# A change to a kernel

A Trainium2 kernel in Tile. Each change is traced through the code before it is run; then its result is given, and at the end why.

## The inputs

From the reference program:

~~~python
D_MODEL = 1024
BATCH = 1
SEQ = 256
DEPTH = 1
CHUNK = 64
RET_HEADS = 4
RET_HEAD_DIM = D_MODEL // 8
RET_WIDTH = RET_HEADS * RET_HEAD_DIM
POOL_WINDOWS = (2, 4, 8, 16)
POOL_GROUPS = len(POOL_WINDOWS)
POOL_GROUP_DIM = D_MODEL // 8
POOL_WIDTH = POOL_GROUPS * POOL_GROUP_DIM
MIX_WIDTH = RET_WIDTH + POOL_WIDTH
IN_WIDTH = 4 * RET_WIDTH + POOL_WIDTH
D_FF = ((8 * D_MODEL // 3 + 127) // 128) * 128
CONV_WIDTH = 3
ROPE_BASE = 10000.0
LN_EPS = 1e-5
RMS_EPS = 1e-6
DEEPNORM_ALPHA = (2.0 * DEPTH) ** 0.25
DEEPNORM_BETA = (8.0 * DEPTH) ** -0.25
Q_BLOCK = 128
HG_HEADS = 8
HG_DK = 128
HG_DV = D_MODEL // HG_HEADS
HG_KW = HG_HEADS * HG_DK
HG_VW = HG_HEADS * HG_DV
FOX_HEADS = 8
FOX_DH = 128
FOX_W = FOX_HEADS * FOX_DH
MEM_LEN = 256
MEM_HEADS = 4
MEM_DH = D_MODEL // MEM_HEADS
D_FF_2 = 2816
N_BRANCH = 2
EPS = 1e-6
IN_SPLITS = [HG_KW, HG_KW, HG_VW, HG_VW, FOX_W, FOX_W, FOX_W, FOX_HEADS, N_BRANCH * D_MODEL]
IN_COLS = sum(IN_SPLITS)
def setup_inputs(seed=0):
    out = dict(first_inputs(seed))
    for name, value in second_inputs(seed + 1).items():
        if name != "x":
            out[name + "_2"] = value
    return out
def setup_inputs(seed=0):
    import zlib
    import numpy as np
    out = dict(_drawn_inputs(seed))
    spreads = {}
    factors = {'conv_b': 8.0, 'b_gate_2': 8.0, 'ffn2_pre_g_2': 3.106, 'ffn2_post_g_2': 4.236}
    for name, (base, spread) in spreads.items():
        noise = np.random.default_rng([zlib.crc32(name.encode()), seed]).standard_normal(out[name].shape)
        drawn = base * np.exp(spread * noise) if base else spread * noise
        out[name] = __import__('jax').numpy.asarray(drawn.astype(out[name].dtype))
    for name, factor in factors.items():
        out[name] = (out[name] * factor).astype(out[name].dtype)
    return out
~~~

## The kernel

This version passes the check below. Parts that the changes do not touch are left out, as marked.

~~~python
from contextlib import ExitStack
import concourse.bass as bass
import concourse.tile as tile
from concourse import mybir
from concourse._compat import with_exitstack
F32 = mybir.dt.float32
F32R = mybir.dt.float32r
U8 = mybir.dt.uint8
AF = mybir.ActivationFunctionType
ALU = mybir.AluOpType
MULT, ADD, SUB, MIN, MAX = ALU.mult, ALU.add, ALU.subtract, ALU.min, ALU.max
D = 1024
T = 256
KD = 8
NFF = 22
LN_EPS = 1e-5
RMS_EPS = 1e-6
ALPHA = 2.0 ** 0.25
RING = 8
RAW = 11
SLOTS = 52
WAITX = 6
WARM = 9
XP = 4
COLS = [
    ("pool_scale", 4), ("ln1_g", 8), ("ln1_b", 8), ("conv_w0", 22), ("conv_w1", 22), ("conv_w2", 22),
    ("conv_b", 22), ("ln2_g", 8), ("ln2_b", 8), ("f1_pre", 8), ("f1_post", 8), ("mix_pre", 8),
    ("lb0", 8), ("lb1", 8), ("hg_g", 8), ("b_gate", 16), ("mix_post", 8), ("mem_pre", 8),
    ("mem_kv", 8), ("mem_post", 8), ("f2_pre", 8), ("f2_post", 8), ("fox_b", 1),
]
ROWS = ["ln1_g", "ln1_b", "ln2_g", "ln2_b", "f1_post", "mix_post", "mem_post", "f2_post"]
COL = {}
_n = 0
for _name, _w in COLS:
    COL[_name] = _n
    _n += _w
NCOL = _n
TAB = [("fmask", 256), ("ident", 128), ("sel", 8)]
TAB1 = [("ropeC", 256), ("ropeS", 256), ("dt", 1024), ("win", 1536)]
TOFF = {}
_n = 0
for _name, _w in TAB:
    TOFF[_name] = (_n, _w)
    _n += _w
NTAB = _n
for _name, _w in TAB1:
    TOFF[_name] = (_n, _w)
    _n += _w
NTAB1 = _n
LEVELS = (0, 1, 2, 4, 8, 16)
MOFF = [0, 128, 192, 256, 320, 384, 448]
FILLS = {'ln1': (8, 5, 5, 5, 2), 'ln2': (4, 4, 4, 4, 16), 'mix': (18, 4, 4, 4, 2), 'mq': (18, 4, 4, 4, 2)}
PIECES = {"p": 4, "v": 4, "q": 4, "k": 4, "g": 4, "wo1": 8, "mk": 8, "mv": 8, "ia": 8, "fa": 8, "qa": 8, "vb": 8,
          "kb": 8, "qb": 8, "gt": 16, "brb": 8, "ga": 8, "bra": 8, "wo2": 8, "mq": 8, "mo": 8}
for _i, _name in enumerate(("val", "up", "up")):
    PIECES.update({f"gate{_i}": NFF, f"{_name}{_i}": NFF, f"down{_i}": NFF})
NP = sum(PIECES.values())
class Stream:
    def __init__(self, nc, w, raw_p, ring_p):
        self.nc, self.w, self.raw_p, self.ring_p = nc, w, raw_p, ring_p
        self.raw = {}
        self.parts = {}
        self.n_dma = self.n_hi = self.n_split = self.n_take = self.n_done = 0
        self.order, self.count = [], {}
    def dma(self):
        t = self.raw_p.tile([128, 1024], F32, tag="w", name="raw")
        self.nc.sync.dma_start(out=t, in_=self.w[self.n_dma])
        self.raw[self.n_dma] = t
        self.n_dma += 1
    def _hi(self):
        if self.n_hi == self.n_dma:
            self.prefetch()
        hi = self.ring_p.tile([128, 1024], F32R, tag="hi", name="whi")
        self.nc.scalar.copy(out=hi, in_=self.raw[self.n_hi])
        self.parts[self.n_hi] = hi
        self.n_hi += 1
    def _lo(self):
        i = self.n_split
        if self.n_hi <= i:
            self._hi()
        lo = self.raw_p.tile([128, 1024], F32R, tag="w", name="wlo")
        self.nc.vector.tensor_sub(out=lo, in0=self.raw.pop(i), in1=self.parts[i])
        self.parts[i] = (self.parts[i], lo)
        self.n_split += 1
        self.prefetch()
    def prefetch(self):
        while self.n_dma < min(NP, self.n_done + RAW - 1):
            self.dma()
    def take(self, name):
        i = self.n_take
        while self.n_split <= i:
            self._lo()
        self.n_take += 1
        n = self.count[name] = self.count.get(name, 0) + 1
        self.order.append((name, n - 1))
        return self.parts.pop(i)
    def done(self, n=1):
        self.n_done += n
    def pump(self, lag=1, most=None):
        if most is None:
            most = 1 if self.n_hi - self.n_take >= RING - 2 else 2
        while most and self.n_hi < min(NP, self.n_done - lag + RING):
            self._hi()
            most -= 1
        self.flush(1)
    def flush(self, keep=0):
        while self.n_split < self.n_hi - keep:
            self._lo()
@with_exitstack
def tile_model(ctx: ExitStack, tc: tile.TileContext, w, xT, xt, memT, memt, cols, rows, tabs, masks, wpool, wfb, out):
    nc = tc.nc
    PE, ACT, DVE = nc.tensor, nc.scalar, nc.vector
    const = ctx.enter_context(tc.tile_pool(name="const", bufs=1))
    raw_p = ctx.enter_context(tc.tile_pool(name="raw", bufs=RAW))
    ring_p = ctx.enter_context(tc.tile_pool(name="ring", bufs=RING))
    act_p = ctx.enter_context(tc.tile_pool(name="act", bufs=SLOTS))
    t1_p = ctx.enter_context(tc.tile_pool(name="t1", bufs=10))
    sm_p = ctx.enter_context(tc.tile_pool(name="sm", bufs=8))
    acc_p = ctx.enter_context(tc.tile_pool(name="acc", bufs=5, space=bass.MemoryType.PSUM))
    att_p = ctx.enter_context(tc.tile_pool(name="att", bufs=2, space=bass.MemoryType.PSUM))
    st_p = ctx.enter_context(tc.tile_pool(name="st", bufs=1, space=bass.MemoryType.PSUM))
    ctx.enter_context(tc.manual_schedule())
    def slot(name, dt=F32, shape=(128, 2, 256)):
        return act_p.tile(list(shape), dt, tag="u2", name=name)
    def t1(name="t1", dt=F32):
        return t1_p.tile([128, 256], dt, tag="t1", name=name)
    def small(name, n=2):
        return sm_p.tile([128, n], F32, tag="sm", name=name)
    def acc():
        return acc_p.tile([128, 512], F32, tag="acc", name="acc")
    def att():
        return att_p.tile([128, 512], F32, tag="att", name="att")
    class Act:
        def __init__(self, name, n, dt=F32, lazy=True):
            self.name, self.dt, self.t = name, dt, [None] * ((n + 1) // 2)
        def __getitem__(self, k):
            if self.t[k // 2] is None:
                self.t[k // 2] = slot(f"{self.name}{k // 2}", self.dt)
            return self.t[k // 2][:, k % 2, :]
        def pair(self, k):
            self[2 * k]
            return self.t[k]
    class HL:
        def __init__(self, name, n):
            self.h, self.l = Act(name + "h", n, F32R), Act(name + "l", n, F32R)
        def __getitem__(self, k):
            return self.h[k], self.l[k]
    c_sb = const.tile([128, NCOL], F32, name="c_sb")
    tab = const.tile([128, NTAB], F32, name="tab")
    mk_sb = const.tile([128, MOFF[-1]], U8, name="mk_sb")
    wpool_sb = slot("wpool", shape=(128, 512))
    rope_sb = slot("rope")
    dt_sb = [slot(f"dt{i}") for i in range(2)]
    win_sb = [slot(f"win{i}", shape=(128, 512)) for i in range(3)]
    wfb_sb = const.tile([128, 64], F32, name="wfb_sb")
    ones = const.tile([128, 1], F32, name="ones")
    eps = const.tile([128, 4], F32, name="eps")
    dummy = const.tile([128, 1], F32, name="dummy")
    sel = const.tile([40, 8], F32R, name="sel")
    onerow = const.tile([8, 256], F32, name="onerow")
    lb = const.tile([128, 2, 8], F32, name="lb")
    a_buf = [const.tile([128, 3, 2, 128], F32, name=f"a_buf{i}") for i in range(2)]
    def col(name, i):
        return c_sb[:, COL[name] + i:COL[name] + i + 1]
    def tb(name):
        a, n = TOFF[name]
        return tab[:, a:a + n]
    ident = tb("ident")
    EPS_LN, EPS_RMS, EPS_HALF = eps[:, 0:1], eps[:, 1:2], eps[:, 2:3]
    ws = Stream(nc, w, raw_p, ring_p)
    def mm3(out, wp, ws_, xp, start, stop):
        wh, wl = ws_(wp[0]), ws_(wp[1])
        PE.matmul(out=out, lhsT=wh, rhs=xp[0], start=start, stop=False)
        PE.matmul(out=out, lhsT=wh, rhs=xp[1], start=False, stop=False)
        PE.matmul(out=out, lhsT=wl, rhs=xp[0], start=False, stop=stop)
    def mm3i(out, xp, xs, wp, ws_, start, stop):
        xh, xl = xs(xp[0]), xs(xp[1])
        wh, wl = ws_(wp[0]), ws_(wp[1])
        PE.matmul(out=out, lhsT=xh, rhs=wh, start=start, stop=False)
        PE.matmul(out=out, lhsT=xh, rhs=wl, start=False, stop=False)
        PE.matmul(out=out, lhsT=xl, rhs=wh, start=False, stop=stop)
    def ksl(k):
        return lambda t: t[:, k * 128:(k + 1) * 128]
    def tok(a):
        return slice(a * 128, (a + 1) * 128)
    def project(name, hl, ps=None):
        wp = ws.take(name)
        ps = ps if ps is not None else acc()[:, 0:256]
        for k in range(KD):
            mm3(ps, wp, ksl(k), hl[k], k == 0, k == KD - 1)
        ws.done()
        return ps
    def project_i(name, hl, before_k=None, after=None):
        ps = [acc(), acc()]
        for p in range(4):
            if before_k:
                before_k(2 * p)
                before_k(2 * p + 1)
            wp = ws.take(name)
            for kk in range(2):
                k = 2 * p + kk
                for a in range(2):
                    mm3i(ps[a], hl[k], lambda t: t[:, tok(a)], wp, lambda t: t[:, kk * 512:(kk + 1) * 512],
                         k == 0, k == KD - 1)
            ws.done()
            if after:
                after()
            elif not before_k and p < 3:
                step()
        return ps
    def wave(names, hl, before_k=None, order=range(KD), K=KD):
        wps = [ws.take(n) for n in names]
        pss = [acc() for _ in names]
        order = list(order)
        for j, k in enumerate(order):
            if before_k:
                before_k(k)
            for wp, ps in zip(wps, pss):
                mm3(ps[:, 0:256], wp, ksl(k), hl[k], j == 0, j == K - 1)
        ws.done(len(names))
        return [ps[:, 0:256] for ps in pss]
    def project_t(name, hl, K, evac, late, order=None, before=None):
        n = K // 2
        for half in range(2):
            ps = [acc(), acc()]
            def part(p, wp, a):
                for kk in range(2):
                    k = 2 * (order[p] if order else p) + kk
                    mm3i(ps[a], hl[k], lambda t: t[:, tok(a)], wp, lambda t: t[:, kk * 512:(kk + 1) * 512],
                         p + kk == 0, 2 * p + kk == K - 1)
            m = n - late * half
            for p in range(m):
                if before and half == 0:
                    before(p)
                wp = ws.take(name)
                for a in range(2):
                    part(p, wp, a)
                ws.done()
                ws.pump()
            wps = [ws.take(name) for _ in range(m, n)]
            ws.flush()
            for a in range(2):
                for p, wp in enumerate(wps, m):
                    part(p, wp, a)
                evac(half, a, ps[a])
            ws.done(n - m)
    bg, bg2 = [], []
    def run_bg(q):
        if q:
            g = q.pop(0)
            try:
                next(g)
                q.insert(min(len(q), 1), g)
            except StopIteration:
                pass
    def tick(n=1):
        for q in (bg, bg2):
            for _ in range(n):
                run_bg(q)
    def step(n=1):
        ws.pump()
        tick(n)
    def drain_bg():
        while bg or bg2:
            tick()
    def tok_sum(st, c, parts):
        for a in range(2):
            for j, p in enumerate(parts):
                PE.matmul(out=st[:, c + a:c + a + 1], lhsT=p[:, tok(a)], rhs=ones, start=j == 0,
                          stop=j == len(parts) - 1)
    def bcast(out, v):
        for a in range(2):
            PE.matmul(out=out[:, tok(a)], lhsT=v[:, a:a + 1].to_broadcast([128, 128]), rhs=ident, start=True,
                      stop=True)
    def rstd_tok(st, c, scale, eps_ap, name, n=2):
        r = small(name, n)
        ACT.activation(out=r, in_=st[:, c:c + n], func=AF.Sqrt, scale=scale, bias=eps_ap)
        DVE.reciprocal(out=r, in_=r)
        return r
    class Presum:
        def __init__(self, n, name):
            self.s, self.first, self.pend, self.name = None, None, None, name
        def add(self, a):
            if self.first is None:
                self.first = a
                return
            if self.pend is not None:
                if self.s is None:
                    self.s = t1(self.name)
                    DVE.tensor_add(out=self.s, in0=self.first, in1=self.pend)
                else:
                    DVE.tensor_add(out=self.s, in0=self.s, in1=self.pend)
            self.pend = a
        def parts(self):
            return [self.s, self.pend]
    behind = []
    def catch_up():
        while behind:
            behind.pop(0)()
    def hilo(hl, k, src):
        ACT.copy(out=hl.h[k], in_=src)
        behind.append(lambda: DVE.tensor_sub(out=hl.l[k], in0=src, in1=hl.h[k]))
    def square_sum(src, to):
        junk = slot("sq", shape=(128, 512))
        ACT.activation(out=junk, in_=src, func=AF.Square, accum_out=to)
    class Rstd:
        def __init__(self, scale=1.0 / D, eps_ap=EPS_RMS):
            self.scale, self.eps, self.ss, self.r = scale, eps_ap, small("ss", 4), small("rstd")
        def add(self, h, a, src):
            i, r = 2 * a + h, self.r[:, a:a + 1]
            square_sum(src, self.ss[:, i:i + 1])
            if h == 0:
                DVE.tensor_scalar(out=r, in0=self.ss[:, i:i + 1], scalar1=self.scale, scalar2=self.eps, op0=MULT, op1=ADD)
            else:
                ACT.activation(out=r, in_=self.ss[:, i:i + 1], func=AF.Sqrt, scale=self.scale, bias=r)
                DVE.reciprocal(out=r, in_=r)
            return r
    def row_pair(name):
        t = [slot(f"{name}{h}", shape=(128, 512)) for h in range(2)]
        for h in range(2):
            i = ROWS.index(name)
            nc.gpsimd.dma_start(out=t[h], in_=rows[i, h * 512:(h + 1) * 512].partition_broadcast(128))
        return t
    def turn(src, j, fills):
        ps = att() if j < 2 or fills else (st_p.tile([128, 512], F32, tag="st", name="st") if j == 2 else acc())
        for kk in range(2):
            for a in range(2):
                PE.transpose(ps[:, kk * 256 + a * 128:kk * 256 + (a + 1) * 128],
                             src[a, j // 2][:, tok((2 * j + kk) % 4)], ident)
        return [ps[:, 0:256], ps[:, 256:512]]
    def turns(src, make, fills, then=None):
        for j in range(4):
            if fills:
                fill(fills[j])
            for kk, v in enumerate(turn(src, j, fills)):
                make(2 * j + kk, v)
            if fills:
                ws.pump(1, 1)
                ws.flush()
        if fills:
            fill(fills[4])
        fill_late()
        ws.pump(1, 1)
        ws.flush()
        if then:
            then()
        ws.pump(1, 3)
        ws.flush()
    memhl = HL("mem", 8)
    mem_k = Act("mk", 8)
    mem_v = [[slot(f"mv{g}", shape=(128, 512)) for g in range(2)] for _ in range(0)]
    mem_vt = {}
    memR = {}
    filler = {"g": None}
    lazy = []
    nmk = [0]
    nmv = [0]
    def fill_gen():
        for i in range(12):
            ps = acc()
            if i < 8:
                f = nmk[0]
                nmk[0] += 1
                wp = ws.take("mk")
                for k in range(KD):
                    mm3(ps[:, 0:256], wp, ksl(k), memhl[k], k == 0, k == KD - 1)
                    if k == 4:
                        fill_late()
                    if k < KD - 1:
                        yield
                ws.done()
                def late(ps=ps, f=f):
                    ACT.copy(out=mem_k[f], in_=ps[:, 0:256])
                    lazy.append(lambda: DVE.tensor_mul(out=mem_k[f], in0=mem_k[f], in1=memR["bc"]))
            else:
                c = nmv[0]
                nmv[0] += 1
                wps = [ws.take("mv"), ws.take("mv")]
                for a in range(2):
                    for k in range(KD):
                        mm3i(ps[:, a * 256:(a + 1) * 256], memhl[k], lambda t: t[:, tok(a)], wps[k // 4],
                             lambda t: t[:, (k % 4) * 256:(k % 4 + 1) * 256], k == 0, k == KD - 1)
                        if a == 0 and k == 4:
                            fill_late()
                        if a == 0 or k < KD - 1:
                            yield
                ws.done(2)
                def late(ps=ps, c=c):
                    vt = mem_vt[c] = slot(f"mv{c}")
                    for b in range(2):
                        ACT.mul(vt[:, b, :], ps[:, b * 256:(b + 1) * 256], memR["tok"][:, b:b + 1])
            filler["late"] = late
            yield
        yield
        yield
        fill_late()
    def fill_late():
        late = filler.pop("late", None)
        if late:
            late()
    filler["g"] = fill_gen()
    def fill(n):
        g = filler["g"]
        while g is not None and n:
            try:
                next(g)
            except StopIteration:
                filler["g"] = g = None
            n -= 1
    x = Act("x", 8)
    for j in range(4):
        nc.sync.dma_start(out=x.pair(j), in_=xT[:, j * 512:(j + 1) * 512])
        ws.dma()
    X = {}
    ws.prefetch()
    nc.gpsimd.tensor_copy(out=eps[:, 3:4], in_=x[WAITX][:, 0:1])
    nc.gpsimd.dma_start(out=c_sb, in_=cols)
    nc.gpsimd.dma_start(out=rope_sb, in_=tabs[:, NTAB:NTAB + 512])
    for i in range(2):
        nc.gpsimd.dma_start(out=dt_sb[i], in_=tabs[:, NTAB + 512 * (i + 1):NTAB + 512 * (i + 2)])
    for i in range(3):
        nc.gpsimd.dma_start(out=win_sb[i], in_=tabs[:, NTAB + 512 * (i + 3):NTAB + 512 * (i + 4)])
    nc.gpsimd.dma_start(out=tab, in_=tabs[:, 0:NTAB])
    nc.gpsimd.dma_start(out=wpool_sb, in_=wpool)
    DVE.memset(ones, 1.0)
    DVE.memset(eps[:, 0:1], LN_EPS)
    DVE.memset(eps[:, 1:2], RMS_EPS)
    DVE.memset(eps[:, 2:3], 4.0 * RMS_EPS)
    DVE.memset(dummy, 1.0)
    nc.gpsimd.memset(onerow, 1.0)
    for i in range(2):
        nc.gpsimd.memset(a_buf[i], 0.0)
    def preload(func):
        ACT.activation(out=dummy, in_=ones, func=func)
    warm = const.tile([128, 512], F32R, name="warm")
    DVE.memset(warm.bitcast(F32), 0.0)
    wps = att()
    for _ in range(WARM):
        PE.matmul(out=wps, lhsT=warm[:, 0:128], rhs=warm, start=True, stop=True)
    hl = HL("x0", 8)
    n_x = [0]
    def x_parts():
        j = n_x[0]
        if j < 4:
            ACT.copy(out=hl.h.pair(j), in_=x.pair(j))
            DVE.tensor_sub(out=hl.l.pair(j), in0=x.pair(j), in1=hl.h.pair(j))
        n_x[0] += 1
        ws.pump(1, 1 if j < XP else 2)
    x_parts()
    pps = project_i("p", hl, after=x_parts)
    p_sb = [slot(f"p{a}", shape=(128, 512)) for a in range(2)]
    for a in range(2):
        ACT.copy(out=p_sb[a], in_=pps[a])
    ws.pump()
    vps = project_i("v", hl)
    v_sb = [slot(f"v{a}", shape=(128, 512)) for a in range(2)]
    for a in range(2):
        ACT.copy(out=v_sb[a], in_=vps[a])
    ws.pump()
    mixin = HL("mix", 8)
    ret = Act("ret", 4)
    sg = Act("sg", 4)
    rsq = {}
    ret_done = []
    def rope(ps, out):
        sw = slot("sw")
        for p0, p1 in ((0, 64), (64, 0)):
            ACT.copy(out=sw[p0:p0 + 64], in_=ps[p1:p1 + 64])
        cs, sn = (rope_sb[:, i:i + 1, :].to_broadcast([128, 2, 256]) for i in range(2))
        DVE.tensor_mul(out=out, in0=ps, in1=cs)
        DVE.tensor_mul(out=sw, in0=sw, in1=sn)
        DVE.tensor_add(out=out, in0=out, in1=sw)
    def retention(h, qk):
        dt = dt_sb[h // 2][:, h % 2, :]
        sc = att()
        PE.matmul(out=sc[:, 0:256], lhsT=qk[:, 1, 0:128], rhs=qk[:, 0, :], start=True, stop=True)
        PE.matmul(out=sc[:, 256:384], lhsT=qk[:, 1, 128:256], rhs=qk[:, 0, 128:256], start=True, stop=True)
        s = slot("rs", shape=(128, 512))
        DVE.tensor_mul(out=s[:, 0:256], in0=sc[:, 0:256], in1=dt)
        DVE.tensor_mul(out=s[:, 256:384], in0=sc[:, 256:384], in1=dt[:, 0:128])
        yield
        o = att()
        hs = slice(h * 128, (h + 1) * 128)
        PE.matmul(out=o[:, 0:256], lhsT=v_sb[0][:, hs], rhs=s[:, 0:256], start=True, stop=False)
        PE.matmul(out=o[:, 128:256], lhsT=v_sb[1][:, hs], rhs=s[:, 256:384], start=False, stop=True)
        ACT.copy(out=ret[h], in_=o[:, 0:256])
        sq = t1("rsq")
        ACT.square(out=sq, in_=o[:, 0:256])
        yield
        st = st_p.tile([128, 512], F32, tag="st", name="st")
        tok_sum(st, 0, [sq])
        r = rstd_tok(st, 0, 1.0 / 128.0, EPS_RMS, "rr")
        yield
        st = st_p.tile([128, 512], F32, tag="st", name="st")
        bcast(st[:, 256:512], r)
        DVE.tensor_mul(out=ret[h], in0=ret[h], in1=st[:, 256:512])
        ret_done.append(h)
    mem_in = Act("memin", 8)
    mem_tok = [slot(f"memt{i}", shape=(128, 512)) for i in range(4)]
    for j in range(4):
        nc.gpsimd.dma_start(out=mem_in.pair(j), in_=memT[:, j * 512:(j + 1) * 512])
    for j in range(4):
# ... lines 503 to 511 left out
    mem_ss = const.tile([128, 4], F32, name="mem_ss")
    def mem_prep():
        for k in range(8):
            g = col("mem_kv", k)
            ACT.mul(memhl.h[k], mem_in[k], g)
            if k % 2:
                j = k // 2
                ACT.activation(out=mem_tok[j], in_=mem_tok[j], func=AF.Square, accum_out=mem_ss[:, j:j + 1])
                yield
            DVE.scalar_tensor_tensor(out=memhl.l[k], in0=mem_in[k], scalar=g, in1=memhl.h[k], op0=MULT, op1=SUB)
    def mem_scale():
        r = const.tile([128, 2], F32, name="memRt")
        DVE.tensor_add(out=r, in0=mem_ss[:, 0:4:2], in1=mem_ss[:, 1:4:2])
        ACT.activation(out=r, in_=r, func=AF.Sqrt, scale=1.0 / D, bias=EPS_RMS)
        DVE.reciprocal(out=r, in_=r)
        memR["tok"] = r
    def mem_bcast():
        st = st_p.tile([128, 512], F32, tag="st", name="st")
        bcast(st[:, 0:256], memR["tok"])
        memR["bc"] = const.tile([128, 256], F32, name="memRb")
        ACT.copy(out=memR["bc"], in_=st[:, 0:256])
# ... lines 533 to 547 left out
        DVE.scalar_tensor_tensor(out=mixin.l[4 + gi], in0=y[:, 0:256], scalar=sc, in1=mixin.h[4 + gi],
                                 op0=MULT, op1=SUB)
    for gi in range(4):
        bg2.append(pool_group(gi))
    bg2.append(mem_prep())
    for h in range(4):
        qk = slot(f"qk{h}")
        ps = acc()
        for i, n in enumerate(("q", "k")):
            project(n, hl, ps[:, i * 256:(i + 1) * 256])
            if i == 0:
                step()
        rope(ps.rearrange("p (i t) -> p i t", i=2), qk)
        step()
        bg.append(retention(h, qk))
    gps = [acc(), acc()]
    for h in range(4):
        project("g", hl, gps[h // 2][:, (h % 2) * 256:(h % 2 + 1) * 256])
        step(2)
    drain_bg()
    preload(AF.Silu)
    for j in range(2):
        ACT.activation(out=sg.pair(j), in_=gps[j].rearrange("p (h t) -> p h t", h=2), func=AF.Silu)
    for j in range(2):
        DVE.tensor_mul(out=ret.pair(j), in0=ret.pair(j), in1=sg.pair(j))
        ACT.copy(out=mixin.h.pair(j), in_=ret.pair(j))
        DVE.tensor_sub(out=mixin.l.pair(j), in0=ret.pair(j), in1=mixin.h.pair(j))
    class Ln:
        def __init__(self, name):
            self.z, self.st = {}, small("lnst", 4 * 6)
            self.rows = row_pair(name + "_g"), row_pair(name + "_b")
        def evac(self, h, a, ps):
            z = self.z[a, h] = slot("z", shape=(128, 512))
            DVE.scalar_tensor_tensor(out=z, in0=X[a, h], scalar=ALPHA, in1=ps, op0=MULT, op1=ADD)
            i = 2 * a + h
            DVE.bn_stats(out=self.st[:, 6 * i:6 * i + 6], in_=z)
            if h:
                mv, r = small("lnmv"), small("lnr")
                DVE.bn_aggr(out=mv, in_=self.st[:, 12 * a:12 * a + 12])
                ACT.activation(out=r[:, 0:1], in_=mv[:, 1:2], func=AF.Sqrt, scale=1.0, bias=EPS_LN)
                DVE.reciprocal(out=r[:, 0:1], in_=r[:, 0:1])
                DVE.scalar_tensor_tensor(out=r[:, 1:2], in0=mv[:, 0:1], scalar=-1.0, in1=r[:, 0:1], op0=MULT, op1=MULT)
                for hh in range(2):
                    z = self.z[a, hh]
                    if a:
                        DVE.tensor_scalar(out=z, in0=z, scalar1=r[:, 0:1], scalar2=r[:, 1:2], op0=MULT, op1=ADD)
                    else:
                        ACT.activation(out=z, in_=z, func=AF.Identity, scale=r[:, 0:1], bias=r[:, 1:2])
        def to_x(self, a, h):
            DVE.tensor_mul(out=X[a, h], in0=self.z[a, h], in1=self.rows[0][h])
            DVE.tensor_add(out=X[a, h], in0=X[a, h], in1=self.rows[1][h])
    def affine_parts(hl, k, v, g, b):
        z = t1("hz")
        ACT.activation(out=z, in_=v, func=AF.Identity, scale=g, bias=b)
        ACT.copy(out=hl.h[k], in_=z)
        DVE.tensor_sub(out=hl.l[k], in0=z, in1=hl.h[k])
    preload(AF.Sqrt)
    mem_scale()
    ln = Ln("ln1")
    project_t("wo1", mixin, KD, ln.evac, 2, order=[2, 3, 0, 1])
    hl = HL("h", 8)
    turns(ln.z, lambda k, v: affine_parts(hl, k, v, col("ln1_g", k), col("ln1_b", k)), FILLS["ln1"])
    preload(AF.Silu)
    for a in range(2):
        for h in range(2):
            lazy.append(lambda a=a, h=h, ln=ln: ln.to_x(a, h))
    hid = HL("hid0", NFF)
    def conv_gate(f, pg):
        h = t1("ch")
        ACT.activation(out=h, in_=pg, func=AF.Identity, scale=col("conv_w2", f), bias=col("conv_b", f))
        catch_up()
        DVE.scalar_tensor_tensor(out=h[:, 1:256], in0=pg[:, 0:255], scalar=col("conv_w1", f), in1=h[:, 1:256],
                                 op0=MULT, op1=ADD)
        DVE.scalar_tensor_tensor(out=h[:, 2:256], in0=pg[:, 0:254], scalar=col("conv_w0", f), in1=h[:, 2:256],
                                 op0=MULT, op1=ADD)
        ACT.activation(out=h, in_=h, func=AF.Silu)
        return h
    def conv_val(f, h, pv):
        DVE.tensor_mul(out=h, in0=h, in1=pv)
        hilo(hid, f, h)
        ws.pump()
        if f == 4:
            mem_bcast()
        if f > 4 and lazy:
            lazy.pop(0)()
    pss = wave(["gate0", "val0"], hl)
    conv_val(0, conv_gate(0, pss[0]), pss[1])
    for f in range(1, NFF):
        h = conv_gate(f, project("gate0", hl))
        ws.pump()
        conv_val(f, h, project("val0", hl))
    lb_t = [small(f"lb{i}", 8) for i in range(3)]
    def lb_make():
        l0, l1 = c_sb[:, COL["lb0"]:COL["lb0"] + 8], c_sb[:, COL["lb1"]:COL["lb1"] + 8]
        m, e0, e1 = lb_t
        DVE.tensor_max(m, l0, l1)
        DVE.tensor_sub(out=e0, in0=l0, in1=m)
        DVE.tensor_sub(out=e1, in0=l1, in1=m)
        ACT.activation(out=e0, in_=e0, func=AF.Exp)
        ACT.activation(out=e1, in_=e1, func=AF.Exp)
        DVE.tensor_add(out=m, in0=e0, in1=e1)
        DVE.reciprocal(out=m, in_=m)
        DVE.tensor_mul(out=lb[:, 0, :], in0=e0, in1=m)
        DVE.tensor_scalar(out=lb[:, 1, :], in0=lb[:, 0, :], scalar1=-1.0, scalar2=1.0, op0=MULT, op1=ADD)
    lb_make()
    preload(AF.Sqrt)
    ln = Ln("ln2")
    gb = const.tile([128, 2, 8], F32, name="gb")
    for i, n in enumerate(("ln2_g", "ln2_b")):
        DVE.tensor_mul(out=gb[:, i, :], in0=c_sb[:, COL[n]:COL[n] + 8], in1=c_sb[:, COL["f1_pre"]:COL["f1_pre"] + 8])
    catch_up()
    project_t("down0", hid, NFF, ln.evac, 3)
    class Post:
        def __init__(self, name, half=False):
            self.rows, self.f = row_pair(name), {}
            self.rf, self.rx = Rstd(4.0 / D, EPS_HALF) if half else Rstd(), Rstd()
        def evac(self, h, a, ps):
            f = self.f[a, h] = slot("f", shape=(128, 512))
            r = self.rf.add(h, a, ps)
            DVE.tensor_mul(out=f, in0=ps, in1=self.rows[h])
            if h:
                for hh in range(2):
                    DVE.scalar_tensor_tensor(out=X[a, hh], in0=self.f[a, hh], scalar=r, in1=X[a, hh], op0=MULT, op1=ADD)
                self.after(a)
        def after(self, a):
            pass
        def sums(self):
            for h in range(2):
                for a in range(2):
                    self.rx.add(h, a, X[a, h])
    class PostN(Post):
        def __init__(self, name, half=False):
            super().__init__(name, half)
            self.xn = {}
        def after(self, a):
            for h in range(2):
                r = self.rx.add(h, a, X[a, h])
            for h in range(2):
                z = self.xn[a, h] = slot("xn", shape=(128, 512))
                DVE.tensor_scalar_mul(out=z, in0=X[a, h], scalar1=r)
    def scaled_parts(hl, k, v, g):
        ACT.mul(hl.h[k], v, g)
        DVE.scalar_tensor_tensor(out=hl.l[k], in0=v, scalar=g, in1=hl.h[k], op0=MULT, op1=SUB)
    def row_of(r):
        st = st_p.tile([128, 512], F32, tag="st", name="st")
        bcast(st[:, 0:256], r)
        return st[:, 0:256]
    def to_sbuf(row):
        b = t1_p.tile([128, 256], F32, tag="rbc", name="rbc", bufs=2)
        ACT.copy(out=b, in_=row)
        return b
    def swiglu(names, hl, rx):
        hid = HL("hid", NFF)
        gate, up = names
        pss = wave([gate, up] * 2, hl)
        r = row_of(rx.r)
        preload(AF.Silu)
        r = to_sbuf(r)
        def gate_evac(pg):
            catch_up()
            g = t1("sw_g")
            DVE.tensor_mul(out=g, in0=pg, in1=r)
            ACT.activation(out=g, in_=g, func=AF.Silu)
            return g
        def up_evac(f, g, pu):
            u = t1("sw_u")
            DVE.tensor_mul(out=u, in0=pu, in1=r)
            DVE.tensor_mul(out=u, in0=u, in1=g)
            hilo(hid, f, u)
            ws.pump()
            if f > 4 and lazy:
                lazy.pop(0)()
        pg = project(gate, hl)
        for f in range(2):
            g = gate_evac(pss[2 * f])
            ws.pump(1, 1)
            up_evac(f, g, pss[2 * f + 1])
        g = gate_evac(pg)
        ws.pump()
        up_evac(2, g, project(up, hl))
        for f in range(3, NFF):
            g = gate_evac(project(gate, hl))
            ws.pump()
            up_evac(f, g, project(up, hl))
        catch_up()
        return hid
    hl = HL("h", 8)
    rx = Rstd()
    def sums():
        for h in range(2):
            for a in range(2):
                ln.to_x(a, h)
                rx.add(h, a, X[a, h])
    turns(ln.z, lambda k, v: affine_parts(hl, k, v, gb[:, 0, k:k + 1], gb[:, 1, k:k + 1]), FILLS["ln2"], sums)
    hid = swiglu(("gate1", "up1"), hl, rx)
    preload(AF.Sqrt)
    post = PostN("f1_post", True)
    project_t("down1", hid, NFF, post.evac, 3)
    hl = HL("h", 8)
    turns(post.xn, lambda k, v: scaled_parts(hl, k, v, col("mix_pre", k)), FILLS["mix"])
    preload(AF.Sigmoid)
    oa = Act("oa", 8)
    oa_rms = Presum(8, "poa")
    i_sb = {}
    hg_done = []
    def hgrn(hp, qa, ka, fa):
        A = a_buf[hp % 2]
        tt = slot("tt", shape=(128, 512))
        Tm, off = fa.rearrange("p h t -> p (h t)"), 0
        iv = i_sb[hp // 2]
        def odd(v, m):
            return v.rearrange("p n (j two c) -> p n j two c", two=2, c=m)[:, :, :, 1, :]
        def level_mm(m):
            n = 64 if m else 128
            s = att()[:, 0:4 * n].rearrange("p (g c) -> p g c", c=n)
            for t in range(2):
                for h in range(2):
                    q = qa[:, h:h + 1, tok(t)]
                    PE.matmul(out=s[:, 2 * t + h, :], lhsT=ka[:, h, tok(t)], rhs=odd(q, m)[:, 0] if m else q[:, 0],
                              start=True, stop=True)
            return s
        Ad = A[:, 0:2].rearrange("p t h c -> p (t h) c")
        def merge(s, m):
            li = LEVELS.index(m)
            mk = mk_sb[:, MOFF[li]:MOFF[li + 1]].unsqueeze(1).to_broadcast([128, 4, MOFF[li + 1] - MOFF[li]])
            if m == 0:
                DVE.copy_predicated(Ad, mk, s)
            else:
                DVE.copy_predicated(odd(Ad, m), mk.rearrange("p n (j c) -> p n j c", c=m),
                                    s.rearrange("p n (j c) -> p n j c", c=m))
        s = level_mm(0)
        merge(s, 0)
        DVE.tensor_mul(out=qa, in0=qa, in1=fa)
        yield
        for m in (1, 2, 4, 8, 16, 32, 64):
            s = level_mm(m)
            if m <= 16:
                merge(s, m)
            else:
                for j, b in enumerate(range(0, 128, 2 * m)):
                    ACT.copy(out=Ad[b:b + m, :, b + m:b + 2 * m], in_=s[b:b + m, :, j * m:(j + 1) * m])
            tv = Tm.rearrange("p (j two) -> p j two", two=2)
            qv = qa.rearrange("p h (j two m) -> p (h j) two m", two=2, m=m)
            kv = ka.rearrange("p h (j two m) -> p (h j) two m", two=2, m=m)
            n = 256 // m
            if m == 1:
                DVE.tensor_mul(out=qv[:, :, 1, 0], in0=qv[:, :, 1, 0], in1=tv[:, :, 0])
                DVE.tensor_mul(out=kv[:, :, 0, 0], in0=kv[:, :, 0, 0], in1=tv[:, :, 1])
            else:
                DVE.tensor_mul(out=qv[:, :, 1, :], in0=qv[:, :, 1, :], in1=tv[:, :, 0:1].to_broadcast([128, n, m]))
                DVE.tensor_mul(out=kv[:, :, 0, :], in0=kv[:, :, 0, :], in1=tv[:, :, 1:2].to_broadcast([128, n, m]))
            if m < 64:
                new = tt[:, off:off + n]
                off += n
                DVE.tensor_mul(out=new, in0=tv[:, :, 0], in1=tv[:, :, 1])
                Tm = new
            yield
        s = att()
        for h in range(2):
            PE.matmul(out=s[:, h * 128:(h + 1) * 128], lhsT=ka[:, h, 0:128], rhs=qa[:, h, 128:256], start=True,
                      stop=True)
        ACT.copy(out=A[:, 2], in_=s[:, 0:256].rearrange("p (h c) -> p h c", h=2))
        yield
        o = att()
        for h in range(2):
            hs = slice(((2 * hp + h) % 4) * 128, ((2 * hp + h) % 4 + 1) * 128)
            PE.matmul(out=o[:, h * 256:(h + 1) * 256], lhsT=iv[0][:, hs], rhs=A[:, 0:3:2, h, :], start=True, stop=False)
            PE.matmul(out=o[:, h * 256 + 128:(h + 1) * 256], lhsT=iv[1][:, hs], rhs=A[:, 1, h, :], start=False,
                      stop=True)
        ov = o.rearrange("p (h t) -> p h t", h=2)
        ACT.copy(out=oa.pair(hp), in_=ov)
        for h in range(2):
            sq = t1("osq")
            ACT.square(out=sq, in_=ov[:, h, :])
            oa_rms.add(sq)
        hg_done.append(hp)
    for g in range(2):
        ips = project_i("ia", hl, after=ws.pump)
        i_sb[g] = [slot(f"i{g}{a}", shape=(128, 512)) for a in range(2)]
        for a in range(2):
            ACT.copy(out=i_sb[g][a], in_=ips[a])
    credit = {"h": 0.0}
    def mix_step(rate=0.8):
        ws.pump()
        credit["h"] += rate
        if credit["h"] >= 1.0:
            credit["h"] -= 1.0
            run_bg(bg)
        run_bg(bg2)
    wfb_h = const.tile([128, 64], F32R, name="wfb_h")
    wfb_l = const.tile([128, 64], F32R, name="wfb_l")
    ACT.copy(out=wfb_h, in_=wfb_sb)
    DVE.tensor_sub(out=wfb_l, in0=wfb_sb, in1=wfb_h)
    for hp in range(4):
        qa, ka, fa = slot("qa"), slot("ka"), slot("fa")
        for h in range(2):
            hd = 2 * hp + h
            ps = project("fa", hl)
            z = t1("fz")
            ACT.activation(out=z, in_=ps, func=AF.Sigmoid)
            ACT.activation(out=fa[:, h, :], in_=z, func=AF.Identity, scale=lb[:, 1, hd:hd + 1],
                           bias=lb[:, 0, hd:hd + 1])
            ACT.activation(out=ka[:, h, :], in_=fa[:, h, :], func=AF.Identity, scale=-1.0, bias=1.0)
            mix_step()
            ps = project("qa", hl)
            z = t1("qz")
            ACT.activation(out=z, in_=ps, func=AF.Sigmoid)
            DVE.tensor_mul(out=qa[:, h, :], in0=ps, in1=z)
            mix_step()
        bg.append(hgrn(hp, qa, ka, fa))
    chl = const.tile([40, 256], F32R, name="chl")
    DVE.memset(chl.bitcast(F32), 0.0)
    ACT.copy(out=sel, in_=tb("sel")[0:40, :])
    fps = acc()
    for k in range(KD):
        mm3(fps[0:8, 0:256], (wfb_h, wfb_l), lambda t: t[:, k * 8:(k + 1) * 8], hl[k], k == 0, k == KD - 1)
    def fox_c():
        z, nz, e = t1("cz"), t1("cn"), t1("ce")
        z, nz, e = z[0:8, :], nz[0:8, :], e[0:8, :]
        DVE.tensor_scalar_add(out=z, in0=fps[0:8, 0:256], scalar1=c_sb[0:8, COL["fox_b"]:COL["fox_b"] + 1])
        DVE.scalar_tensor_tensor(out=nz, in0=z, scalar=-1.0, in1=z, op0=MULT, op1=MIN)
        ACT.activation(out=e, in_=nz, func=AF.Exp)
        ACT.activation(out=e, in_=e, func=AF.Ln, bias=1.0)
        yield
        DVE.scalar_tensor_tensor(out=z, in0=z, scalar=0.0, in1=e, op0=MIN, op1=SUB)
        DVE.tensor_tensor_scan(nz, onerow, z, 0.0, op0=MULT, op1=ADD)
        ACT.copy(out=chl[0:8, :], in_=nz)
        DVE.tensor_sub(out=chl[32:40, :], in0=nz, in1=chl[0:8, :])
# ... lines 876 to 916 left out
    for g in range(2):
# ... lines 918 to 921 left out
        for h in range(4 * g, 4 * g + 4):
            qkh = slot("fqk")
            ps = project("kb", hl)
            ACT.copy(out=qkh[:, 1, :], in_=ps)
            mix_step()
            if g:
                run_bg(bg2)
            ps = project("qb", hl)
            ACT.mul(qkh[:, 0, :], ps, nscale)
            mix_step()
# ... lines 932 to 934 left out
    for f in range(8):
        ps = project("gt", hl)
        if bg2 or raw and f < 2:
            ACT.activation(out=gates[f], in_=ps, func=AF.Identity, bias=col("b_gate", f))
# ... lines 939 to 946 left out
    for f in range(8):
        ACT.copy(out=yb[f], in_=project("brb", ob))
        mix_step()
    for f in raw:
        ACT.activation(out=gates[f], in_=gates[f], func=AF.Sigmoid)
    for f in range(8):
        ps = project("gt", hl)
        z = t1("gz")
        ACT.activation(out=z, in_=ps, func=AF.Sigmoid, bias=col("b_gate", 8 + f))
# ... lines 956 to 959 left out
    def u_make(h):
        catch_up()
        DVE.scalar_tensor_tensor(out=sgs[h], in0=oa[h], scalar=col("hg_g", h), in1=sgs[h], op0=MULT, op1=MULT)
        hilo(u, h, sgs[h])
# ... lines 964 to 966 left out
    for h in range(8):
        ps = project("ga", hl)
        if h == 0:
            st = st_p.tile([128, 512], F32, tag="st", name="st")
# ... lines 971 to 973 left out
        if h == 1:
            bcast(st[:, 256:512], r)
        ws.pump()
        ACT.activation(out=sgs[h], in_=ps, func=AF.Silu)
        u_make(h)
# ... lines 979 to 986 left out
    def y_evac(f, pa):
        DVE.tensor_mul(out=gates[f], in0=pa, in1=gates[f])
        DVE.tensor_add(out=gates[f], in0=gates[f], in1=yb[f])
        catch_up()
        hilo(y, f, gates[f])
    ws.flush()
    pss = wave(["bra"] * 2, u)
    for f in range(2):
        y_evac(f, pss[f])
        ws.pump()
    for f in range(2, 8):
        y_evac(f, project("bra", u))
        ws.pump()
    catch_up()
    preload(AF.Sqrt)
    post = PostN("mix_post")
    project_t("wo2", y, KD, post.evac, 2)
    hl = HL("h", 8)
# ... lines 1005 to 1048 left out
    for f in range(8):
        ps = pss[f] if f < 2 else project("mq", hl)
        ACT.mul(mq[f], ps, -1.0 / 16.0)
        if f % 2:
            bg.append(mem_att(f // 2))
        ws.pump()
        if f > 1:
            tick(1 + f % 2)
    def mo_k(p):
        if p:
            tick()
        while p not in att_done:
            tick()
        if p == 3:
            preload(AF.Sqrt)
    post = Post("mem_post")
    project_t("mo", mo_in, KD, post.evac, 2, before=mo_k)
    hl = HL("h", 8)
# ... lines 1067 to 1071 left out
    def out_evac(h, a, ps):
        fg[a, h] = slot("fg", shape=(128, 512))
        r = rf.add(h, a, ps)
        DVE.tensor_mul(out=fg[a, h], in0=ps, in1=g_tok[h])
        if h:
            for hh in range(2):
                DVE.scalar_tensor_tensor(out=X[a, hh], in0=fg[a, hh], scalar=r, in1=X[a, hh], op0=MULT, op1=ADD)
                (nc.sync, nc.scalar)[hh].dma_start(out=out[tok(a), hh * 512:(hh + 1) * 512], in_=X[a, hh])
# ... lines 1080 to 1085 left out
    def put(name, v):
        a, n = TOFF[name]
        tabs[:v.shape[0], a:a + n] = v
# ... lines 1089 to 1099 left out
        same = (j // 64) == (i // 64)
# ... lines 1101 to 1125 left out
def _pieces(inputs, order):
    import numpy as np
    def ii(a):
        K, F = a.shape
        v = a.reshape(K // 128, 128, F // 128, 128).transpose(2, 0, 1, 3).reshape(-1, 8, 128, 128)
        return v.transpose(0, 2, 1, 3).reshape(-1, 128, 1024)
    def tokens(a, n):
        K, F = a.shape
        per = 1024 // n
        v = a.reshape(K // 128 // per, per, 128, F // n, n).transpose(3, 0, 2, 1, 4)
        return v.reshape(-1, 128, 1024)
# ... lines 1137 to 1144 left out
    for n, s in ((1, "ffn1"), (2, "ffn2")):
        wi = a[f"{s}_w_in_2"][0]
        p[f"gate{n}"], p[f"up{n}"] = ii(wi[:, :ff]), ii(wi[:, ff:])
        p[f"down{n}"] = tokens(a[f"{s}_w_down_2"][0], 512)
    w2 = a["w_in_2"][0]
# ... lines 1150 to 1161 left out
def kernel(**inputs):
# ... lines 1163 to 1168 left out
    def feat(t):
        return t.reshape(T, 8, 128).transpose(2, 1, 0).reshape(128, 2048)
# ... lines 1171 to 1186 left out
    def tokens(t):
        return t.reshape(2, 128, 2, 512).transpose(1, 0, 2, 3).reshape(128, 2048)
# ... lines 1189 to 1197 left out
    args = [nc.dram_tensor("in_w_dram", (NP, 128, 1024), F32, kind="ExternalInput").ap()]
    args += [nc.dram_tensor(k, v.shape, mybir.dt.from_np(v.dtype), kind="ExternalInput").ap() for k, v in arrays.items()]
    args.append(nc.dram_tensor("out_0_dram", (T, D), F32, kind="ExternalOutput").ap())
# ... lines 1201 to 1207 left out
~~~

## The check

Each version is built for the chip and then run in the instruction-level simulator with its race detector on. The run must end, and the outputs must be finite and agree with the reference within bounds. A version can fail by a data race, a semaphore race, a deadlock, NaN or inf, wrong values, a read of memory that it has not written, or a refusal by the build. The simulator fills memory that was never written with NaN and refuses most reads of bytes that still belong to an earlier tile. Tile gives a tile its slot at its first write; tiles of one tag take their slots in the order in which the code first writes them, while other ready work may be reordered; a deadlock over slots is found when the kernel is built. The race detector takes semaphore waits and drains, with what follows from them, as order. Queue order serves between TensorE's matmuls and transposes, except in the row-tile case below; on another engine it does not order a compute instruction's write after an earlier compute instruction's read, whatever the distance. It also counts as data races, when nothing orders them, two engines on one PSUM bank and 32-partition quadrant, reads included; two matmuls from different row tiles of one tiling mode into one bank and quadrant; and two Pool instructions in which different Q7 cores both read or both write the same 16 partitions, the cores being counted from each operand's start partition. A wait on an engine's compute instruction covers its earlier compute instructions. Most reads of SBUF or PSUM bytes last written under another tensor's name are refused, padding included.

## Change 1, to the kernel above

~~~diff
--- before.py
+++ after.py
@@ -340,11 +340,9 @@
         if fills:
             fill(fills[4])
         fill_late()
-        ws.pump(1, 1)
-        ws.flush()
         if then:
             then()
-        ws.pump(1, 3)
+        ws.pump(1, 4)
         ws.flush()
     memhl = HL("mem", 8)
     mem_k = Act("mk", 8)
@@ -700,6 +698,7 @@
         hid = HL("hid", NFF)
         gate, up = names
         pss = wave([gate, up] * 2, hl)
+        pg = project(gate, hl)
         r = row_of(rx.r)
         preload(AF.Silu)
         r = to_sbuf(r)
@@ -717,7 +716,6 @@
             ws.pump()
             if f > 4 and lazy:
                 lazy.pop(0)()
-        pg = project(gate, hl)
         for f in range(2):
             g = gate_evac(pss[2 * f])
             ws.pump(1, 1)
~~~

### Trace

1. The hunks in order.
   - `turns`: the `ws.pump(1, 1)`/`ws.flush()` before `then()` goes, and the later `ws.pump(1, 3)` becomes `ws.pump(1, 4)`. This touches tags `hi` (8 slots) and `w` (11 slots), on ACT, DVE and the sync queue.
   - `swiglu`: `pg = project(gate, hl)` is written before `row_of(rx.r)`. This touches tag `acc` (5 banks), `st` (1 bank) and the PE order.
   - `swiglu`: the old `pg` line is removed.

2. Can four `_hi` calls in one pump run past the ring? The loop stops at `self.n_hi < min(NP, self.n_done - lag + RING)`. With lag 1 that gives at most n_done+7 high parts, so seven live tiles in eight slots. The old pair allowed 1+3=4 against the same bound, and no `done` stands between them. If n_done=100 and n_hi=103, both forms end at 107. Closed by the loop condition.

3. Can `_hi` index a raw piece that is not loaded? When `self.n_hi == self.n_dma`, `prefetch` runs up to n_done+10, above n_done+7, or up to NP, which the pump also respects. Tag `w` holds n_dma-n_done, at most 10, plus one during the subtract that replaces raw by lo: 11 of 11. Postponing the flush adds no raw, since prefetch has the same limit.

4. Does `then` need the removed pump? The printed `sums` reads `ln.z`, `X` and `rx`, and writes `X` and a `u2` scratch. No weight tile is involved. The `mq` call is in omitted lines; its count limit is the same one.

5. The moved project: does it read anything unwritten? It reads `hl` and a stream piece taken through `_lo`, both written earlier in the code. Names are taken in the same order, gate, up, gate, up, gate, so `_pieces` sees no change. `r` is still written by `to_sbuf` before `gate_evac` reads it, and the bcast operand `rx.r` is finished in `sums`.

6. Bank count at the first swiglu. `wave([gate, up] * 2, hl)` opens four `acc` tiles and `pg` opens a fifth. None of the four is read before `gate_evac`. Does the filler hold another?
   - `fill_gen` opens `ps = acc()` per piece. An mk piece spends seven yields for k=0..6 and one after `late` is set, so eight calls.
   - `FILLS['ln1']` sums to 25 and `FILLS['ln2']` to 32, so 57 calls by then: 7×8+1.
   - Call 56 finishes piece 6, and `fill_late()` at the end of `turns` evacuates it. Call 57 opens piece 7, issues k=0, and yields. Its bank stays held until `FILLS['mix']` resumes it.
   - No printed call to `fill` comes earlier, and the omitted lines before this point are a short DMA stretch and `pool_group`.
   
   Live tiles are therefore 1+4+1=6 for five banks.

7. The older order has the same six, so how does it move? On PE: wave, bcast, project. The `pg` matmul waits for a bank. Meanwhile bcast is already done, ACT copies `r`, and DVE runs `DVE.tensor_mul(out=g, in0=pg, in1=r)` on `pss[0]`, whose only reader that is. The bank is freed and PE goes on. The count of six is thus consistent with passing code.

8. The same with the new order. PE: wave, project, bcast. The first `pg` matmul needs a bank. The earliest release is `gate_evac(pss[0])` on DVE, which needs `r`; `r` needs `ACT.copy(out=b, in_=row)`, which needs bcast into `st`, and bcast is written behind `pg` on PE. The other holder, filler piece 7, gets its remaining matmuls only in the later `mix` turns. With PE kept in written order, as `tc.manual_schedule()` suggests, this is a closed cycle. Only lifting the ready bcast over the blocked matmul would open it; the printed code does not settle whether that mode does so.

9. Remaining places. `st` has one bank, its previous tile is evacuated in `mem_bcast`, and `turn` uses `att` while fills are given, so `st` is free. The `hi` ring at the fifth take holds few tiles because `ws.done(len(names))` precedes it. No PSUM bank is shared by two live tiles, so no collision arises.

10. Weighing. The stream hunk is neutral. The moved project puts a sixth `acc` request ahead of the `bcast` on PE that its release depends on. The forecast is a slot deadlock found at build. The residual doubt is reordering within the PE stream, or a filler call in unseen lines.

Verdict before the run: it deadlocks (chance of passing: 29 in 100).

### Result

The version deadlocked.

~~~text
DeadlockException: Deadlock detected!
Tile acc_3657 (needed by I-3658, InstMatmult from kernel.py::173) is waiting for a slot of tag 'acc' (without tag= or offset=, a tile's tag is its name) of pool 'acc' (bufs=5); all of that tag's slots are held by acc_3513, acc_3557, acc_3558, acc_3559, acc_3560.
If the tiles on a line above must be live at the same time, raise bufs= for their tag or give some of them another tag.
  line 1199, in kernel: with _tile.TileContext(nc) as tc:
~~~

## Trying a fix

Step 8 found this fault: `acc_3657` is the moved `pg`, `acc_3557` to `acc_3560` the four of `wave`, `acc_3513` the filler's held bank. Five slots cannot serve six. `pg` needs a bank whose release does not wait for `row_of`; `att` has two.

~~~diff
--- before.py
+++ after.py
@@ -699,5 +699,5 @@
         gate, up = names
         pss = wave([gate, up] * 2, hl)
-        pg = project(gate, hl)
+        pg = project(gate, hl, att()[:, 0:256])
         r = row_of(rx.r)
         preload(AF.Silu)
~~~

With `pg` in `att`, the filler and the wave fill exactly five `acc` banks, and PE reaches bcast without asking for a sixth. `turn` reads its `att` tiles out before `swiglu`, and `gate_evac(pg)` frees this one before later turns. PSUM stays at eight banks, and the order of weight pieces is unchanged. The doubt left is an `att` holder in omitted lines before the last `swiglu`, or a fault that the merged pump hid. Chance of passing: 90 in 100.

The patched version passed the check.

The run confirms that `pg` in `att` ends the deadlock with both parts of the change kept; it was not run on a chip. The patch cures the fault: the matmuls of `pg` no longer wait for an `acc` slot. The only order it adds in the printed lines is the slot order of `att`, of which it holds one bank until `gate_evac(pg)`. "Five slots cannot serve six" is too strict: the older order made the same six requests and passed, because a slot could be released while the sixth request waited. "`turn` reads its `att` tiles out" is inexact: `turn` fills them, and `make` reads them. The doubt about omitted lines brought no failure. The merged pump was never run alone.

## Why change 1 failed

The deciding rule comes from the message and the code: a first write waits for a free slot of its tag, and under `tc.manual_schedule()` TensorE work written behind that write waits with it. Before the change, `row_of(rx.r)` stood ahead of `pg`. The request was the sixth even then, but `r` did not depend on it, so the multiply in `gate_evac` could free `pss[0]`. The wait was finite.

On a chip. The build stops while the instructions are being ordered, so no program exists and nothing reaches a chip.

The trace in hindsight. The forecast was right. Step 8 decided it, on the count of step 6, and the build refused the version as expected. The result settles the doubt in steps 8 and 10: the ready `bcast` was not lifted over the blocked matmul. Step 8's reading of `tc.manual_schedule()` was a guess that the failing run fits. Step 4 on `mq` and the filler count in step 6 leaned partly on left-out lines. Step 4's list for `sums` is also short: it reads the rows of `ln` and writes the tiles of `rx` too, none of them a weight tile. That the patched version passes with `pg` outside `acc` fits the count of six.

To carry over. When the first write of a tile is moved earlier in a kernel scheduled in written order, count the tiles of its tag live at that point, fillers included. If they outnumber the slots, check that the release it waits for does not depend on an instruction written behind that first write on the same engine.
